# A change to a kernel

A Trainium2 kernel in raw Bass. Each change is traced through the code before it is run; then its result is given, and at the end why.

## The inputs

From the reference program:

~~~python
D_MODEL = 1024
BATCH = 1
SEQ = 256
DEPTH = 2
GRID_W = 64
CTX_LEN = 256
HEAD_DIM = 64
FOURIER_GROUPS = 4
FOURIER_GROUP_CH = 64
FOURIER_W = FOURIER_GROUPS * FOURIER_GROUP_CH
G_HEADS = 8
G_KV = 2
G_GROUP = G_HEADS // G_KV
W_HEADS = 4
W_KV = 2
W_GROUP = W_HEADS // W_KV
WINDOW = 128
Q_BLOCK = 128
N_BRANCH = 3
SPLIT_SIZES = (FOURIER_W,
               G_HEADS * HEAD_DIM, G_KV * HEAD_DIM, G_KV * HEAD_DIM,
               W_HEADS * HEAD_DIM, W_KV * HEAD_DIM, W_KV * HEAD_DIM,
               N_BRANCH * D_MODEL)
IN_W = sum(SPLIT_SIZES)
ROPE_THETA = 10000.0
N_EXPERTS = 16
CAPACITY_FACTOR = 2
EXPERT_FF = D_MODEL
EPS = 1e-6
NEG_INF = -1e30
DEPTH_2 = 1
CHUNK = 64
GLA_HEADS = 4
GLA_DK = 64
GLA_DV = 128
GLA_INNER = GLA_HEADS * GLA_DV
GLA_RANK = 16
GLA_GATE_NORM = 16.0
SSD_HEADS = 8
SSD_P = 64
SSD_N = 64
SSD_GROUPS = 2
SSD_INNER = SSD_HEADS * SSD_P
SSD_CONV_DIM = SSD_INNER + 2 * SSD_GROUPS * SSD_N
CONV_K = 3
D_MIX = GLA_INNER + SSD_INNER
def setup_inputs(seed=0):
    out = dict(first_inputs(seed))
    for name, value in second_inputs(seed + 1).items():
        if name != "x":
            out[name + "_2"] = value
    return out
def setup_inputs(seed=0):
    import zlib
    import numpy as np
    out = dict(_drawn_inputs(seed))
    spreads = {}
    factors = {'b_ada': 3.889,
     'norm1_g': 3.868,
     'q_norm_g': 8.0,
     'k_norm_g': 8.0,
     'sink': 8.0,
     'norm2_g': 2.735,
     'conv_b_2': 5.67,
     'gla_bg_f_2': 4.813,
     'gla_bg_b_2': 4.282,
     'd_skip_2': 4.48}
    for name, (base, spread) in spreads.items():
        noise = np.random.default_rng([zlib.crc32(name.encode()), seed]).standard_normal(out[name].shape)
        drawn = base * np.exp(spread * noise) if base else spread * noise
        out[name] = __import__('jax').numpy.asarray(drawn.astype(out[name].dtype))
    for name, factor in factors.items():
        out[name] = (out[name] * factor).astype(out[name].dtype)
    return out
~~~

## The kernel

This version passes the check below. Parts that the changes do not touch are left out, as marked.

~~~python
from contextlib import ExitStack
import numpy as np
import concourse.bass as bass
from concourse import mybir
F32 = mybir.dt.float32
ACT = mybir.ActivationFunctionType
ALU = mybir.AluOpType
AX = mybir.AxisListType.X
P = 128
D = 1024
KD = D // P
KH = KD // 2
SEQ = 256
TILES = 4
DEPTH = 2
# ... lines 16 to 31 left out
def constants():
    parts, at = [], 0
# ... lines 34 to 41 left out
    put("ident", np.eye(P))
# ... lines 43 to 80 left out
    def step(self, name, k=1):
# ... lines 82 to 94 left out
        before = self.holder.get(r)
# ... lines 96 to 104 left out
        self.turn.remove(r)
def stream_of(t):
    return t // 2
def build(nc: bass.Bass, A, out):
    with ExitStack() as ctx:
        def sb(name, *shape):
            return ctx.enter_context(nc.sbuf_tensor(name, [P, *shape], F32))
        class Sems:
            def __init__(self):
                self.made = {}
            def __call__(self, name):
                if name not in self.made:
                    self.made[name] = ctx.enter_context(nc.semaphore(name))
                return self.made[name]
        S = Sems()
        X = sb("x_tokens", TILES, D)
        ring = sb("weight_ring", RING, SLOT)
        const = sb("const", sum(n for _, n in CONST.values()))
        gate_rows = sb("gate_rows", 4, 512)
        row_tmp = gate_rows[:, 3, :]
        arena = sb("arena", 23552)
        vec_in = sb("vec_in", 4, P)
        vecs = sb("vecs", 4, P)
# ... lines 128 to 133 stand in the diff
        vec_rows = sb("vec_rows", 2, 3, KD)
        sinks = sb("sinks", 2, 4)
        small = sb("small", 176)
        banks = [ctx.enter_context(nc.psum_tensor(f"bank{i}", [P, 512], F32)) for i in range(2 * POOL)]
        pool_banks = {"D": banks[:POOL], "A": banks[POOL:]}
        def bank_of(pool, n):
            return pool_banks[pool][(n - 1) % POOL]
        def C(name, *dims):
            at, n = CONST[name]
            v = const[:, at:at + n]
            if len(dims) == 2:
                v = v.rearrange("p (a b) -> p a b", a=dims[0])
            return v
        def area(at, *dims):
            n = int(np.prod(dims))
            v = arena[:, at:at + n]
            if len(dims) == 2:
                v = v.rearrange("p (a b) -> p a b", a=dims[0])
            if len(dims) == 3:
                v = v.rearrange("p (a b c) -> p a b c", a=dims[0], b=dims[1])
            return v
        ident = C("ident")
# ... lines 156 to 207 left out
        for l in range(DEPTH):
# ... lines 209 to 211 left out
        for at, ap in ((0, A["norm_mix_pre_2"][0]), (8, A["norm_ffn_pre_2"][0]), (16, A["c_2"][0]), (24, A["c_ctx_2"]),
                       (32, A["b_mod_2"][0]), (80, A["conv_b_2"][0]), (86, A["gla_bg_f_2"][0]), (88, A["gla_bg_b_2"][0])):
# ... lines 214 to 217 left out
        for l in range(DEPTH):
# ... lines 219 to 234 left out
        block = ctx.enter_context(nc.Block())
# ... lines 236 to 246 left out
        def wide(r):
            return slot(r).rearrange("p (k n) -> p k n", n=D)
        def slot_view(r, width=512):
            return slot(r).rearrange("p (k n) -> p k n", n=width)
        EARLY_STEPS, LATE_STEPS = mod_steps()
        LAYERS = [
            dict(w_mod=A["w_ada"][0], b_mod=A["b_ada"], row=0),
            dict(w_mod=A["w_ada"][1], b_mod=A["b_ada"], row=1),
            dict(w_mod=A["w_mod_2"][0], b_mod=A["b_mod_2"], row=0),
# ... lines 256 to 272 left out
        cum_s = sb("ssd_prefix_sums", 514)
# ... lines 274 to 280 left out
        seg = (hT[:, 2:5, SEQ:512], hT[:, 5:8, SEQ:512])
# ... lines 282 to 318 left out
        rows2 = sb("gla_ssd_gains", 648)
# ... lines 320 to 339 left out
        def pe_block2(pe, T, next_slot, release, turn, turn_pair, bank, dense, broadcast_gate):
            due = T.step
            turn_pair(xnb)
            def rows_of(pool, r, c0, m, first=False):
                b = bank(pool)
                for k in range(KD):
                    if first and k % KH == 0:
# ... lines 347 to 397 left out
            def own_half(name, t, b, half):
                w = own_weights(name)
                for k in range(KH * half, KH * half + KH):
# ... lines 401 to 427 left out
            def row_out(h):
                for row in (h, 8 + h):
                    pe.wait_ge(S("freeA"), due("freeA"))
                    b = bank_of("A", T.n["freeA"])
                    pe.matmul(b[:, 0:258], ident[0:16, row:row + 1].to_broadcast([16, P]), cum_s[0:16, 0:258],
# ... lines 433 to 494 left out
            for g in range(2):
                for n in range(2):
                    q = 64 * g + 32 * n
                    b = bank("A")
                    pe.matmul(b[:, :], ident[q:q + 2, q:q + 1].to_broadcast([2, P]), gate_rows[q:q + 2, 2, :],
# ... lines 500 to 518 left out
            for c0 in range(0, D_FF, 512):
# ... lines 520 to 523 left out
                for blk in range(min(4, (D_FF - c0) // P)):
                    pe.wait_ge(S("freeD"), due("freeD"))
                    b = bank_of("D", T.n["freeD"])
                    for n, r in enumerate((rg, ru)):
                        for k in range(KD):
                            if c0 == 0 and blk == 0 and n == 0 and k % KH == 0:
# ... lines 530 to 559 left out
        def dve_block2(dve, T, modulate_stream):
# ... lines 561 to 570 left out
                dve.tensor_copy(x_raw[:, blk, :], b[:, 0:SEQ]).then_inc(S("freeD"), 1)
# ... lines 572 to 578 left out
                dve.tensor_scalar(xbc[:, blk, :], x_raw[:, blk, :], tap(1, 1), None, ALU.mult).then_inc(S("dve_step"), 1)
# ... lines 580 to 598 left out
            dve.tensor_scalar(dt_raw[0:16, :], b[0:16, 0:SEQ], dt_bias, None, ALU.add).then_inc(S("freeD"), 1)
# ... lines 600 to 607 left out
                dve.tensor_scalar(gates[:, n, :], b[:, 0:SEQ], vecs[:, 2, 86 + n:87 + n], None, ALU.add).then_inc(S("freeD"), 1)
# ... lines 609 to 615 left out
                dve.tensor_scalar(qc[:, blk, :], b[:, 0:SEQ], SCALE, None, ALU.mult).then_inc(S("freeD"), 1)
# ... lines 617 to 621 left out
            dve.tensor_scalar(a_rows[0:16, :], dt_rows[0:16, :], neg_a, None, ALU.mult).then_inc(S("dve_step"), 1)
# ... lines 623 to 626 left out
            dve.tensor_tensor_scan(lat[:, 1:257], a_rows[0:16, :], a_rows[0:16, :], 0.0, ALU.add, ALU.min).then_inc(S("dve_step"), 1)
            dve.wait_ge(S("dve_step"), due("dve_step"))
            dve.tensor_copy(decays[0:16, 0, :], lat[:, 1:257]).then_inc(S("dve_step"), 1)
# ... lines 630 to 633 left out
            dve.scalar_tensor_tensor(out=gates, in0=gates, scalar=0.0, in1=gate_tmp, op0=ALU.min, op1=ALU.subtract).then_inc(S("dve_step"), 1)
            dve.wait_ge(S("dve_step"), due("dve_step"))
            dve.tensor_scalar(gates, gates, 1.0 / 16.0, None, ALU.mult).then_inc(S("dve_step"), 1)
# ... lines 637 to 640 left out
                dve.tensor_tensor_scan(cum_g[:, 2 * n, 1:257], gates[:, n, :], gates[:, n, :], 0.0, ALU.add, ALU.min).then_inc(S("dve_step"), 1)
# ... lines 642 to 645 left out
                dve.tensor_copy(QD[:, blk, :], f[:, 1:257]).then_inc(S("dve_step"), 1)
# ... lines 647 to 658 left out
                dve.tensor_tensor(v[:, 0, :, :, 1, :], f1[:, :, :, 1, :], mf, ALU.subtract).then_inc(S("dve_step"), 1)
                dve.wait_ge(S("dve_step"), due("dve_step"))
                dve.tensor_tensor(v[:, 0, :, :, 0, :], mb, b0[:, :, :, 0, :], ALU.subtract).then_inc(S("dve_step"), 1)
                dve.wait_ge(S("dve_step"), due("dve_step"))
                dve.tensor_tensor(v[:, 1, :, :, 0, :], mf, f1[:, :, :, 0, :], ALU.subtract).then_inc(S("dve_step"), 1)
# ... lines 664 to 669 left out
                dve.tensor_tensor(v[:, 0], v[:, 0], qc, ALU.mult).then_inc(S("dve_step"), 1)
# ... lines 671 to 682 left out
                        dve.tensor_copy(att8[:, par, :], b[:, :]).then_inc(S("freeD"), 1)
# ... lines 684 to 689 left out
                        dve.tensor_tensor(dst, src, mask.unsqueeze(1).to_broadcast([P, 4, P]), ALU.mult).then_inc(S("freeD"), 1)
# ... lines 691 to 703 left out
                dve.tensor_tensor(QD[:, 2 * d:2 * d + 2, :], QD[:, 2 * d:2 * d + 2, :], qc, ALU.mult).then_inc(S("dve_step"), 1)
# ... lines 705 to 711 left out
                dve.tensor_tensor(bc_g[:, 0:4:3, :], tiles_[:, 0:4:3, :], C("after").unsqueeze(1).to_broadcast([P, 2, P]), ALU.mult).then_inc(S("dve_step"), 1)
# ... lines 713 to 716 left out
                dve.tensor_copy(bc_g[:, 1:3, :], tiles_[:, 1:3, :]).then_inc(S("freeD"), 1)
# ... lines 718 to 721 left out
            dve.tensor_copy(cols[:, 0:160], b[:, 0:160]).then_inc(S("freeD"), 1)
# ... lines 723 to 742 left out
                    dve.tensor_tensor(y, y, tmp, ALU.add).then_inc(S("dve_step"), 1)
# ... lines 744 to 748 left out
                dve.tensor_tensor(y, y, lev_tmp, ALU.add).then_inc(S("dve_step"), 1)
# ... lines 750 to 760 left out
                dve.tensor_scalar(iv[:, 0:n], sc[:, 0:n], 1.0 / width, EPS, ALU.mult, ALU.add).then_inc(S("dve_step"), 1)
# ... lines 762 to 764 left out
            def col(j, n):
                return cols[:, 80 * j + n:80 * j + n + 1]
            def head_weights(h):
                dve.wait_ge(S("seg_exp_ready"), due("seg_exp_ready"))
                w = W[:, h % 3, :]
                s = seg[h % 2]
                products = BC[:, h // 4, :]
                for out_, src, scalar, by in ((w[:, 0:128], s[:, 0, 0:128], col(0, h), products[:, 0:128]),
                                              (s[:, 1, 128:256], s[:, 1, 128:256], col(0, 8 + h), BC_back[:, h // 4, 0:128]),
                                              (w[:, 128:256], s[:, 0, 128:256], col(0, h), products[:, 128:256]),
                                              (w[:, 256:384], s[:, 2, 0:128], col(1, 8 + h), products[:, 256:384]),
                                              (w[:, 384:512], s[:, 1, 0:128], col(1, h), products[:, 384:512]),
                                              (s[:, 2, 128:256], s[:, 2, 128:256], col(1, 8 + h), BC_back[:, h // 4, 128:256])):
                    dve.scalar_tensor_tensor(out=out_, in0=src, scalar=scalar, in1=by, op0=ALU.mult, op1=ALU.mult).then_inc(S("dve_step"), 1)
# ... lines 779 to 788 left out
                dve.tensor_copy(o, b[:, :]).then_inc(S("freeD"), 1)
                dve.wait_ge(S("freeD"), due("freeD"))
                dve.tensor_tensor(prod2, o, o, ALU.mult).then_inc(S("dve_step"), 1)
                dve.wait_ge(S("dve_step"), due("dve_step"))
                dve.tensor_reduce(sc[:, 4 * t:4 * t + 4], prod2.rearrange("p (h v) -> p h v", h=4), AX, ALU.add).then_inc(S("dve_step"), 1)
# ... lines 794 to 802 left out
                dve.tensor_tensor(o3, o3, gla_gain.unsqueeze(1).to_broadcast([P, 4, P]), ALU.mult).then_inc(S("dve_step"), 1)
                dve.wait_ge(S("dve_step"), due("dve_step"))
                dve.tensor_tensor(o, o, silu_r[:, h - 2, :], ALU.mult).then_inc(S("dve_step"), 1)
# ... lines 806 to 810 left out
                dve.tensor_tensor(y, y, intra[:, :, own], ALU.add).then_inc(S("dve_step"), 1)
# ... lines 812 to 819 left out
                dve.tensor_tensor(o3, o3, bc(rs[:, 4 * g:4 * g + 4], P), ALU.mult).then_inc(S("dve_step"), 1)
# ... lines 821 to 834 left out
                dve.tensor_copy(oT2[:, k, :], b[:, 0:SEQ]).then_inc(S("freeD"), 1)
# ... lines 836 to 843 left out
                dve.tensor_scalar(iv[:, t:t + 1], c, 1.0 / D, iv[:, t:t + 1] if n else EPS, ALU.mult, ALU.add).then_inc(S("dve_step"), 1)
# ... lines 845 to 848 left out
                dve.tensor_tensor(Y[:, t, n * 512:n * 512 + 512], b[:, :], gate3_b[:, g, n * 512:n * 512 + 512], ALU.mult).then_inc(S("freeD"), 1)
# ... lines 850 to 887 left out
        def act_block2(act, T, square, root_tile, modulate_stream, log1p_exp_neg_abs):
# ... lines 889 to 930 left out
            for n, blk in enumerate((4, 5, 0, 1, 2, 3)):
                act.wait_ge(S("conv_ready"), due("conv_ready"))
                act.activation(xbc[:, blk, :], xbc[:, blk, :], ACT.Silu, bias=vecs[:, 2, 80 + blk:81 + blk]).then_inc(S("act_step"), 1)
# ... lines 934 to 958 left out
            def head_exp(h):
                if h > 1:
                    act.wait_ge(S("w_ready"), h - 1)
                s = seg[h % 2]
                act.wait_ge(S("fullA"), due("fullA"))
                b = bank_of("A", T.n["fullA"])
                act.activation(s[:, 0, :], b[:, 1:257], ACT.Relu, scale=-1.0, bias=cols[:, 16 + h:17 + h]).then_inc(S("act_step"), 1)
                act.wait_ge(S("act_step"), due("act_step"))
                act.activation(s[:, 1, 0:128], b[:, 129:257], ACT.Relu, scale=-1.0, bias=cols[:, 96 + h:97 + h]).then_inc(S("freeA"), 1)
# ... lines 968 to 970 left out
                act.activation(s[:, 1, 128:256], b[:, 0:128], ACT.Relu, bias=back_cols[:, h:h + 1]).then_inc(S("act_step"), 1)
                act.wait_ge(S("act_step"), due("act_step"))
                act.activation(s[:, 2, :], b[:, 0:256], ACT.Relu, bias=back_cols[:, 8 + h:9 + h]).then_inc(S("freeA"), 1)
# ... lines 974 to 1052 left out
                    act.wait_ge(S("out_ready_rows"), 2 * t + n + 1)
                    act.dma_start(out[0, t * P:t * P + P, n * 512:n * 512 + 512], X[:, t, n * 512:n * 512 + 512]).then_inc(S("out_stored"), 16)
            act.wait_ge(S("out_stored"), 64)
        rows2_loads = [(gla_gain, A["gla_norm_2"][0].partition_broadcast(P)), (ssd_gain, A["ssd_norm_2"][0].partition_broadcast(P)),
                       (skip_gain, A["d_skip_2"][0].partition_broadcast(P))]
        for at, d in ((0, "f"), (8, "b")):
            rows2_loads.append((small[at:at + 8, 100:101], A[f"dt_bias_{d}_2"][0].rearrange("(h a) -> h a", a=1)))
            rows2_loads.append((small[at:at + 8, 101:102], A[f"a_log_{d}_2"][0].rearrange("(h a) -> h a", a=1)))
        N_ROWS2 = len(rows2_loads)
        @block.tensor
        def _(pe):
            T = Tally()
            due = T.step
            def release(pool, units=1):
                for _ in range(units):
                    released.append(("full" + pool, T.n["free" + pool]))
            def release_half(mm, units):
                mm.then_inc(S("half_read"), 1)
                T.step("half_read")
                for _ in range(units):
                    released.append(("half_read", T.n["half_read"]))
            slots = Slots()
            def next_slot():
# ... lines 1076 to 1084 stand in the diff
                    pe.wait_ge(S(f"slot_landed{r0}"), due(f"slot_landed{r0}", 16))
                    r1 = next_slot()
                    pe.wait_ge(S(f"slot_landed{r1}"), due(f"slot_landed{r1}", 16))
                    for k in range(KH):
                        for half, r in ((0, r0), (1, r1)):
# ... lines 1090 to 1100 stand in the diff
                    for k in range(KD):
# ... lines 1102 to 1110 stand in the diff
            def turn_streams(src, tiles, strided=False):
                for k in range(KD):
                    pool = "DA"[k % 2]
                    pe.wait_ge(S("free" + pool), due("free" + pool))
                    b = bank_of(pool, T.n["free" + pool])
                    for t in tiles:
                        mm = turn(b[:, t * P:t * P + P], src[:, t, every8(k) if strided else slice(k * P, k * P + P)])
                        if t == tiles[-1]:
                            mm.then_inc(S("full" + pool), 1)
            def dense(pool, t, r, lhs, c0=0, c1=512, ks=KD, signal=None):
                pe.wait_ge(S("free" + pool), due("free" + pool))
                b = bank_of(pool, T.n["free" + pool])
                for k in range(ks):
                    mm = pe.matmul(b[:, 0:c1 - c0], lhs[:, k, t * P:t * P + P], slot_view(r)[:, k, c0:c1],
                                   start=(k == 0), stop=(k == ks - 1))
                mm.then_inc(S("full" + pool), 1)
                return mm
            def broadcast_gate(l, g, streams):
                for s in range(streams):
                    for n in range(2):
                        q = 64 * g + 32 * n
                        rows_ = slice(q, q + 2)
                        pe.wait_ge(S("freeD"), due("freeD"))
                        b = bank_of("D", T.n["freeD"])
                        pe.matmul(b[:, :], ident[rows_, q + s:q + s + 1].to_broadcast([2, P]), gate_rows[rows_, l, :],
# ... lines 1136 to 1272 left out
            def dense_half(b, t, r, lhs, half):
                for k in range(KH * half, KH * half + KH):
# ... lines 1275 to 1295 left out
            def spread_shifts():
                pe.wait_ge(S("shift_sums_ready"), due("shift_sums_ready"))
                b = bank("D")
                for s in range(2):
                    mm = pe.matmul(b[:, s * E:s * E + E], ident[0:2, s:s + 1].to_broadcast([2, P]), shift_sums, start=True, stop=True)
# ... lines 1301 to 1336 left out
            def broadcast_gate2(l, streams):
                for s in range(streams):
                    for n in range(2):
                        q = 64 + 32 * n
                        b = bank("A")
                        pe.matmul(b[:, :], ident[q:q + 2, q + s:q + s + 1].to_broadcast([2, P]), gate_rows[q:q + 2, l, :],
# ... lines 1343 to 1355 left out
            def attention(l, streams):
# ... lines 1357 to 1369 left out
                if -1 in LATE_STEPS[l]:
                    mod_step(*LATE_STEPS[l][-1])
# ... lines 1372 to 1378 left out
                for step, (s, t, grp) in enumerate(groups):
# ... lines 1380 to 1392 left out
                    turned = T.n["freeA"]
                    probs_turned_jobs[l, step] = turned
# ... lines 1395 to 1399 left out
                    pe.wait_ge(S("freeA"), POOL + turned)
# ... lines 1401 to 1409 left out
                    if step in LATE_STEPS[l]:
                        mod_step(*LATE_STEPS[l][step])
                return T.n["freeA"]
            def experts(l):
# ... lines 1414 to 1456 left out
                def gate_up_lone(e, half, b):
# ... lines 1458 to 1461 left out
                    for k in range(KH):
                        for n in range(2):
                            for c, r in ((64 * n, rg), (64 * n + 32, ru)):
                                mm = pe.matmul(b[c:c + R, :], xgT[1][:, KH * half + k, e, :], wide(r)[:, k, n * 512:n * 512 + 512],
                                               start=(half == 0 and k == 0), stop=(half == 1 and k == KH - 1))
# ... lines 1467 to 1471 left out
                def gate_up_both(e, half, banks_):
# ... lines 1473 to 1476 left out
                    for k in range(KH):
                        for n in range(2):
                            for c, r in ((0, rg), (64, ru)):
                                mm = pe.matmul(banks_[n][c:c + R, :], xgT[l][:, KH * half + k, e, 0:R], wide(r)[:, k, n * 512:n * 512 + 512],
                                               start=(half == 0 and k == 0), stop=(half == 1 and k == KH - 1))
                            if half == 1 and k == KH - 1:
# ... lines 1483 to 1493 left out
                def down(e):
# ... lines 1495 to 1497 left out
                    for half in range(2):
                        r = next_slot()
                        pe.wait_ge(S(f"slot_landed{r}"), due(f"slot_landed{r}", 16))
                        for k in range(KH):
                            for n in range(2):
                                mm = pe.matmul(b[64 * n:64 * n + R, :], hidT[:, KH * half + k, 0:R], wide(r)[:, k, n * 512:n * 512 + 512],
                                               start=(half == 0 and k == 0), stop=(half == 1 and k == KH - 1))
# ... lines 1505 to 1595 left out
                def broadcast_final_gain():
                    pe.wait_ge(S("final_gain_landed"), 2 * 16)
                    for q in (0, 32):
                        b = bank("A")
                        pe.matmul(b[:, :], ident[q:q + 2, q:q + 1].to_broadcast([2, P]), gate_rows[q:q + 2, 0, :],
# ... lines 1601 to 1608 left out
                late = bank("D")
                late_job = T.n["freeD"]
                pair = next_pair(0)
# ... lines 1612 to 1616 left out
                gate_up(0, 0, pair)
                for k in range(5, KD):
                    gather(l, last, k, late if k == 6 else bank("A"), "DA"[k % 2])
# ... lines 1620 to 1623 left out
                gate_up(0, 1, pair)
# ... lines 1625 to 1627 left out
                for e in range(E):
                    turned = next_bank()
                    if e + 1 < E:
                        pair = next_pair(e + 1)
                        gate_up(e + 1, 0, pair)
                    turn_hidden(e, turned)
                    if l == 0 and e == 0:
                        turn_picks(0, 0, "A")
                        turn_picks(0, 1, "A")
                        put_copied[0] = T.n["freeA"]
                        broadcast_gate2(0, 2)
                    if e + 1 < E:
                        gate_up(e + 1, 1, pair)
                    if e == 4:
                        pe.wait_ge(S("freeA"), POOL + put_copied[l])
                    if e % 4 == 0 and e:
                        pe.wait_ge(S("out_ready"), due("out_ready", 4))
                        scatter(e // 4 - 1)
                    if l and e == 6:
                        broadcast_final_gain()
                    down(e)
                    if l:
                        context_piece(e)
                pe.wait_ge(S("out_ready"), due("out_ready", 4))
                scatter(3)
                slots.drop(RING)
            pe.wait_ge(S("ident_landed"), 16)
            pe.wait_ge(S("vecs0_landed"), 16 * N_VEC0)
            pe.wait_ge(S("small_ready"), due("small_ready"))
# ... lines 1657 to 1674 stand in the diff
                experts(l)
            pe_block2(pe, T, next_slot, release, turn, turn_pair, bank, dense, broadcast_gate)
        @block.sync
        def _(sp):
            T = Tally()
            due = T.step
            slots = Slots()
            layer = [0]
            def load(*pieces):
                r, before = slots.take()
                if before is not None:
                    signal, jobs = released[before]
                    sp.wait_ge(S(signal), jobs)
                elif r >= RING:
                    signal, jobs = extra_free[layer[0], r]
                    sp.wait_ge(S(signal), jobs)
                for dst, src in pieces:
                    sp.dma_start(dst(r), src).then_inc(S(f"slot_landed{r}"), 16)
            def load_cols(w, c0, c1):
                wd = c1 - c0
                load((lambda r: slot_view(r)[:, :, 0:wd], big(w, c0, c1)))
            def load_mod_step(cur, turned):
                if cur:
                    w = LAYERS[cur[0]]["w_mod"][:, cur[1] * D:cur[1] * D + D].rearrange("(h k p) n -> h p k n", h=2, p=P)
                    for half in range(2):
                        load((lambda r: wide(r), w[half]))
# ... lines 1701 to 1704 left out
            for step in EARLY_STEPS:
                load_mod_step(*step)
            sp.wait_ge(S("gate_rows_clear"), 1)
            for l, L in enumerate(LAYERS):
                for g in range(2):
                    for n in range(2):
                        src = L["b_mod"][L["row"], (2 + 3 * g) * D + 512 * n:(2 + 3 * g) * D + 512 * n + 512]
                        q = 64 * g + 32 * n
                        sp.dma_start(gate_rows[q:q + 2, l, :], src.partition_broadcast(2)).then_inc(S("gate_bias_landed"), 16)
            for l in range(DEPTH):
# ... lines 1715 to 1722 left out
                for step in LATE_STEPS[l].values():
# ... lines 1724 to 1737 left out
                def load_gate_up(e):
                    for half in range(2):
                        for name in ("w_gate_e", "w_up_e"):
                            load((lambda r: wide(r), halves[name][e, half]))
                layer[0] = l
                slots.add(RING, 4)
                if l:
                    slots.lend(BORROWED, 5)
                slots.holder.pop(RING, None)
                load_gate_up(0)
                for e in range(E):
                    if e + 1 < E:
                        load_gate_up(e + 1)
                    for half in range(2):
                        load((lambda r: wide(r), halves["w_down_e"][e, half]))
                    if l and e == 2:
                        load_cols(A["w_in_2"][0], B_X, B_X + 512)
                    if l and e == 3:
                        load_outer()
                    if l and e == 4:
                        load_cols(A["w_in_2"][0], B_K, B_K + 256)
                    if l and e == 5:
# ... lines 1760 to 1765 stand in the diff
            due = T.step
            def norm(dst, tiles):
                for t in tiles:
                    dve.tensor_tensor_reduce(dst[:, t, :], X[:, t, :], X[:, t, :], 1.0, 0.0, ALU.mult, ALU.add,
                                             ss[:, t:t + 1]).then_inc(S("dve_step"), 1)
                    dve.wait_ge(S("dve_step"), due("dve_step"))
                n = len(tiles)
                dve.tensor_scalar(inv[:, 0:n], ss[:, 0:n], 1.0 / D, EPS, ALU.mult, ALU.add).then_inc(S("dve_step"), 1)
                dve.wait_ge(S("dve_step"), due("dve_step"))
                dve.reciprocal(inv[:, 0:n], inv[:, 0:n]).then_inc(S("inv_ready"), 1)
                dve.wait_ge(S("inv_ready"), due("inv_ready"))
                dve.wait_ge(S("rstd_ready"), due("rstd_ready"))
# ... lines 1778 to 1784 stand in the diff
                    b = bank_of("D", T.n["fullD"])
                    if cur == (0, 2):
                        dve.wait_ge(S("gate_bias_landed"), due("gate_bias_landed", 12 * 16))
                    q = 64 * (seg // 3 if seg % 3 == 2 else seg % 3)
                    g = gate_rows[q:q + 34, l if seg % 3 == 2 else 3, :]
                    if seg % 3 == 2:
                        dve.tensor_tensor(g, b[0:34, :], g, ALU.add).then_inc(S("dve_step"), 1)
                    else:
                        dve.tensor_copy(g, b[0:34, :]).then_inc(S("dve_step"), 1)
                    dve.wait_ge(S("dve_step"), due("dve_step"))
                    dve.tensor_tensor(g, b[64:98, :], g, ALU.add).then_inc(S("freeD"), 1)
                    dve.wait_ge(S("freeD"), due("freeD"))
                    if seg % 3 != 2:
                        dve.memset(flag, 0.0).then_inc(S("seg_row_ready"), 1)
# ... lines 1799 to 1811 stand in the diff
                        dve.wait_ge(S("dve_step"), due("dve_step"))
            def modulate(dst, which, streams):
                for k in range(0, KD, 2):
                    dve.wait_ge(S("fullD"), due("fullD"))
                    b = bank_of("D", T.n["fullD"])
                    for s in range(streams):
                        signal = "freeD" if s == streams - 1 else "dve_step"
                        dve.tensor_scalar(dst[:, k, s * SEQ:s * SEQ + SEQ], b[:, s * SEQ:s * SEQ + SEQ],
                                          mod_cols[:, which, 0, k, s:s + 1], mod_cols[:, which, 1, k, s:s + 1],
                                          ALU.mult, ALU.add).then_inc(S(signal), 1)
                        dve.wait_ge(S(signal), due(signal))
                    dve.memset(flag, 0.0).then_inc(S("hT_ready_dve"), 1)
                    dve.wait_ge(S("hT_ready_dve"), due("hT_ready_dve"))
            def heads_norm(l, own):
                dve.wait_ge(S(f"smalls_landed_{l}"), 16 * N_SMALL)
                spans = [(t, 0 if t in own else 8) for t in range(TILES)]
                for t, h0 in spans:
                    n = 10 - h0
                    z = Z[:, t, GQ + h0 * HD:GQ + 10 * HD]
                    sq = head_sq[:, 0:n * HD]
                    dve.tensor_tensor(sq, z, z, ALU.mult).then_inc(S("dve_step"), 1)
                    dve.wait_ge(S("dve_step"), due("dve_step"))
                    dve.tensor_reduce(head_ss[:, 10 * t + h0:10 * t + 10], sq.rearrange("p (h d) -> p h d", d=HD),
                                      AX, ALU.add).then_inc(S("dve_step"), 1)
                    dve.wait_ge(S("dve_step"), due("dve_step"))
                dve.tensor_scalar(head_inv, head_ss, 1.0 / HD, EPS, ALU.mult, ALU.add).then_inc(S("dve_step"), 1)
# ... lines 1838 to 1847 left out
                        dve.tensor_tensor(z3, z3, rs, ALU.mult).then_inc(S("dve_step"), 1)
                        dve.wait_ge(S("dve_step"), due("dve_step"))
                        dve.tensor_tensor(z3, z3, qk_gain[:, l, which, :].unsqueeze(1).to_broadcast([P, n, HD]), ALU.mult).then_inc(S("dve_step"), 1)
# ... lines 1851 to 1858 left out
                    dve.tensor_tensor(d, x, c, ALU.mult).then_inc(S("dve_step"), 1)
                    dve.wait_ge(S("dve_step"), due("dve_step"))
                dve.tensor_tensor(x0, tmp[0], tmp[1], ALU.subtract).then_inc(S("dve_step"), 1)
                dve.wait_ge(S("dve_step"), due("dve_step"))
                dve.tensor_tensor(x1, tmp[2], tmp[3], ALU.add).then_inc(S("dve_step"), 1)
# ... lines 1864 to 1867 left out
                dve.tensor_copy(qT[:, 0:4, t * P:t * P + P], b[:, :].rearrange("p (j i) -> p j i", i=P)).then_inc(S("freeD"), 1)
# ... lines 1869 to 1875 left out
            def attention(l, streams):
# ... lines 1877 to 1902 left out
                for step, (s, t, grp) in enumerate(groups):
# ... lines 1904 to 1913 left out
                    if step - 1 in LATE_STEPS[l]:
                        mod_step(*LATE_STEPS[l][step - 1])
# ... lines 1916 to 1919 left out
                if len(groups) - 1 in LATE_STEPS[l]:
                    mod_step(*LATE_STEPS[l][len(groups) - 1])
                dve.wait_ge(S("fullA"), probs_turned_jobs[l, len(groups) - 1])
            def mixer(l):
                own = range(TILES) if l == 0 else range(2)
                def take_z(u, tiles=(0, 2)):
                    for t in tiles:
# ... lines 1927 to 1933 left out
                        elif u:
# ... lines 1935 to 2105 left out
            def choose(s):
# ... lines 2107 to 2113 left out
                for _ in range(CAP // 8):
# ... lines 2115 to 2360 left out
                    take_last_scatter()
            dve.memset(small[:, :], 0.0).then_inc(S("dve_step"), 1)
            dve.wait_ge(S("dve_step"), due("dve_step"))
            dve.memset(w_router_pad[:, 2 * KD * E:], 0.0).then_inc(S("router_pad_clear"), 1)
            dve.wait_ge(S("router_pad_clear"), due("router_pad_clear"))
            for _ in range(POOL):
                dve.memset(flag, 0.0).then_inc(S("freeD"), 1)
                dve.wait_ge(S("freeD"), due("freeD"))
            dve.memset(gate_rows[:, :, :], 0.0).then_inc(S("gate_rows_clear"), 1)
            dve.wait_ge(S("gate_rows_clear"), due("gate_rows_clear"))
            dve.memset(ones, 1.0).then_inc(S("small_ready"), 1)
            dve.wait_ge(S("small_ready"), due("small_ready"))
            dve.memset(silu_pad[:, :], 0.0).then_inc(S("small_ready_a"), 1)
            dve.wait_ge(S("small_ready_a"), due("small_ready_a"))
            dve.wait_ge(S("fullD"), due("fullD"))
            b = bank_of("D", T.n["fullD"])
            dve.tensor_copy(vecs[:, 0, 0:VEC_ROWS[0]], b[:, 0:VEC_ROWS[0]]).then_inc(S("freeD"), 1)
            dve.wait_ge(S("freeD"), due("freeD"))
            dve.memset(flag, 0.0).then_inc(S("vecs0_ready"), 1)
            dve.wait_ge(S("vecs0_ready"), due("vecs0_ready"))
            for t in range(0, TILES, 2):
                dve.wait_ge(S("ctx_landed" if t else "x_landed"), 16)
                start_tile(t)
# ... lines 2384 to 2390 stand in the diff
                signal = "freeD" if v == 3 else "dve_step"
                dve.tensor_copy(vecs[:, v, 0:VEC_ROWS[v]], b[:, v * P:v * P + VEC_ROWS[v]]).then_inc(S(signal), 1)
                dve.wait_ge(S(signal), due(signal))
# ... lines 2394 to 2400 stand in the diff
                mixer(l)
                experts(l)
            dve_block2(dve, T, modulate_stream)
        @block.scalar
        def _(act):
            T = Tally()
            due = T.step
            def norm(n):
                act.wait_ge(S("inv_ready"), due("inv_ready"))
                act.activation(rstd[:, 0:n], inv[:, 0:n], ACT.Sqrt).then_inc(S("rstd_ready"), 1)
                act.wait_ge(S("rstd_ready"), due("rstd_ready"))
            def heads_norm():
                act.wait_ge(S("inv_ready"), due("inv_ready"))
                act.activation(head_rstd, head_inv, ACT.Sqrt).then_inc(S("rstd_ready"), 1)
                act.wait_ge(S("rstd_ready"), due("rstd_ready"))
            def modulate(dst, which, streams):
                for k in range(1, KD, 2):
                    act.wait_ge(S("fullA"), due("fullA"))
                    b = bank_of("A", T.n["fullA"])
                    for s in range(streams):
                        signal = "freeA" if s == streams - 1 else "act_step"
                        act.activation(dst[:, k, s * SEQ:s * SEQ + SEQ], b[:, s * SEQ:s * SEQ + SEQ], ACT.Identity,
                                       scale=mod_cols[:, which, 0, k, s:s + 1], bias=mod_cols[:, which, 1, k, s:s + 1]).then_inc(S(signal), 1)
# ... lines 2424 to 2426 left out
            def attention(l, streams):
                groups = [(t // 2, t, grp) for t in range(2 * streams) for grp in range(3)]
                def exponentiate(step, s, t, grp):
# ... lines 2430 to 2432 left out
                    for h in range(4):
                        signal = "exp_ready" if h == 3 and grp < 2 else "act_step"
                        act.activation(probs[:, h, 0:nk], probs[:, h, 0:nk], ACT.Exp, bias=neg[:, h:h + 1],
# ... lines 2436 to 2473 left out
            def mixer(l):
# ... lines 2475 to 2482 left out
                def take_z(u):
                    for t in range(1, TILES, 2):
# ... lines 2485 to 2491 left out
                        elif u:
# ... lines 2493 to 2543 left out
            def modulate_stream(which, s, dst, odd=1):
                for i in range(2):
                    act.wait_ge(S("fullA"), due("fullA"))
                    b = bank_of("A", T.n["fullA"])
                    for j in range(2):
# ... lines 2549 to 2551 left out
                        act.activation(dst[:, k, at:at + SEQ], b[:, j * SEQ:j * SEQ + SEQ], ACT.Identity,
                                       scale=mod_cols[:, which, 0, k, s:s + 1], bias=mod_cols[:, which, 1, k, s:s + 1]).then_inc(S(signal), 1)
# ... lines 2554 to 2561 left out
            def log1p_exp_neg_abs(dst, src):
# ... lines 2563 to 2566 left out
                act.activation(dst, dst, ACT.Ln, bias=ones[0:dst.shape[0], :]).then_inc(S("act_step"), 1)
# ... lines 2568 to 2585 left out
            def modulate_tokens(l, s):
                for i in (1, 3):
                    act.wait_ge(S("fullA"), due("fullA"))
                    b = bank_of("A", T.n["fullA"])
                    for j in range(2):
                        k = 4 * (i // 2) + 1 + 2 * j
                        signal = "freeA" if j else "act_step"
                        act.activation(h2T[l][s][:, k, :], b[:, j * SEQ:j * SEQ + SEQ], ACT.Identity,
                                       scale=mod_cols[:, 2 * l + 1, 0, k, s:s + 1], bias=zero).then_inc(S(signal), 1)
# ... lines 2595 to 2601 left out
            def take_gathered(l, s, ks):
                for k in ks:
                    act.wait_ge(S("fullA"), due("fullA"))
                    b = bank_of("A", T.n["fullA"])
                    act.activation(xgT[l][:, k, :, CAP * s:CAP * s + CAP], b[:, :].rearrange("p (e c) -> p e c", c=CAP),
                                   ACT.Identity, scale=mod_cols[:, 2 * l + 1, 0, k, s:s + 1], bias=mod_cols[:, 2 * l + 1, 1, k, s:s + 1]).then_inc(S("freeA"), 1)
                    act.wait_ge(S("freeA"), due("freeA"))
            def experts(l):
# ... lines 2610 to 2617 left out
                def scale_rows(s):
                    for t in (2 * s, 2 * s + 1):
                        act.activation(xn2[:, t, :], X[:, t, :], ACT.Identity, scale=rstd[:, t:t + 1], bias=zero).then_inc(S("gather_rows_ready"), 1)
# ... lines 2621 to 2664 left out
                def context_takes(e):
# ... lines 2666 to 2679 left out
                    if e == 3:
                        act.wait_ge(S("block2_rows_landed"), 16 * N_ROWS2)
                        b = take_bank()
                        act.activation(dt_raw_c[0:16, :], b[0:16, 0:SEQ], ACT.Identity, bias=dt_bias).then_inc(S("act_step"), 1)
# ... lines 2684 to 2689 left out
                    if e == 4:
                        for blk in range(2):
                            context_copy(kc_c[:, blk, :], take_bank()[:, 0:SEQ])
                        for d in range(2):
                            b = take_bank()
                            for blk in range(2):
                                n = 2 * d + blk
                                signal = "freeA" if blk else "act_step"
                                act.activation(gates_c[:, n, :], b[:, blk * SEQ:blk * SEQ + SEQ], ACT.Identity,
                                               bias=vecs[:, 2, 86 + n:87 + n]).then_inc(S(signal), 1)
# ... lines 2700 to 2705 left out
                    if e == 5:
# ... lines 2707 to 2709 left out
                        for blk in range(6):
                            act.activation(xbc_c[:, blk, :], xbc_c[:, blk, :], ACT.Silu, bias=vecs[:, 2, 80 + blk:81 + blk]).then_inc(S("act_step"), 1)
# ... lines 2712 to 2799 left out
            for _ in range(POOL):
# ... lines 2801 to 2823 left out
            for l in range(DEPTH):
# ... lines 2825 to 2845 left out
~~~

## The check

Each version is built for the chip and then run in the instruction-level simulator with its race detector on. The run must end, and the outputs must be finite and agree with the reference within bounds. A version can fail by a data race, a semaphore race, a deadlock, NaN or inf, wrong values, a read of memory that it has not written, or a refusal by the build. The simulator fills memory that was never written with NaN and refuses most reads of bytes that still belong to an earlier tile.

## Change 1, to the kernel above

~~~diff
--- before.py
+++ after.py
@@ -128,6 +128,7 @@
         silu_pad = sb("silu_c", 78)
         silu_c = silu_pad[:, 0:48].rearrange("p (l k s) -> p l k s", l=3, k=KD)
         mod_cols = sb("mod_cols", 3 * 2, 2, KD, 2)
+        mod_turned = sb("mod_turned", 2, 2, KD)
         w_router_pad = sb("w_router", 2 * KD * E + E)
         w_router = w_router_pad[:, 0:2 * KD * E].rearrange("p (l k e) -> p l k e", l=2, k=KD)
         qk_gain = sb("qk_gain", 2, 2, HD)
@@ -1076,9 +1077,10 @@
                 return slots.take()[0]
             def turn(dst, src):
                 return pe.transpose(dst, src, ident[0:src.shape[0], 0:src.shape[0]])
-            def mod_step(cur, turned):
+            def mod_step(cur, turned, late=True):
                 if cur:
                     l, seg = cur
+                    by_partition = late and seg % 3 != 2 and not (l < DEPTH and seg > 2)
                     pe.wait_ge(S("freeD"), due("freeD"))
                     b = bank_of("D", T.n["freeD"])
                     r0 = next_slot()
@@ -1090,11 +1092,14 @@
                             for n in range(2):
                                 at = 64 * half + 32 * n
                                 col = 2 * (KD * l + KH * half + k)
-                                mm = pe.matmul(b[at:at + 32, :], silu_pad[:, col:col + 32], wide(r)[:, k, n * 512:n * 512 + 512],
+                                row = wide(r)[:, k, n * 512:n * 512 + 512]
+                                if by_partition:
+                                    row = wide(r)[:, k, :].rearrange("q (k p) -> q p k", p=P)[:, 64 * n:64 * n + 64, :]
+                                mm = pe.matmul(b[at:at + 32, :], silu_pad[:, col:col + 32], row,
                                                start=(k == 0), stop=(k == KH - 1))
                     mm.then_inc(S("fullD"), 1)
                     release("D", 2)
-                if turned:
+                if turned and not late:
                     pe.wait_ge(S("seg_row_ready"), due("seg_row_ready"))
                     pe.wait_ge(S("freeD"), due("freeD"))
                     b = bank_of("D", T.n["freeD"])
@@ -1102,9 +1107,7 @@
                         for n in range(2):
                             base = 64 * (turned[1] % 3)
                             q, pair = slice(base, base + 34), slice(base + 32 * n, base + 32 * n + 2)
-                            if turned[0] < DEPTH and turned[1] > 2:
-                                mm = pe.matmul(b[64 * n:64 * n + 64, 2 * k:2 * k + 2], row_tmp[q, k:512:KD], ident[q, pair], start=True, stop=True)
-                            elif k // KH == n:
+                            if k // KH == n:
                                 at = (k % KH) * P
                                 mm = pe.matmul(b[:, 2 * k:2 * k + 2], row_tmp[q, at:at + P], ident[q, pair], start=True, stop=True)
                     mm.then_inc(S("fullD"), 1)
@@ -1657,18 +1660,18 @@
             b = bank("D")
             turn(b[:, 0:VEC_ROWS[0]], vec_in[0:VEC_ROWS[0], 0, :]).then_inc(S("fullD"), 1)
             pe.wait_ge(S("silu_c_ready"), due("silu_c_ready", 2))
-            mod_step(*EARLY_STEPS[0])
+            mod_step(*EARLY_STEPS[0], late=False)
             pe.wait_ge(S("vecs_landed"), 16 * (N_VEC - N_VEC0))
             b = bank("D")
             for v in range(1, 4):
                 mm = turn(b[:, v * P:v * P + VEC_ROWS[v]], vec_in[0:VEC_ROWS[v], v, :])
             mm.then_inc(S("fullD"), 1)
-            mod_step(*EARLY_STEPS[1])
+            mod_step(*EARLY_STEPS[1], late=False)
             turn_half(xn, 0, "A", 1)
             pe.wait_ge(S("silu_c_ready"), due("silu_c_ready", 4))
-            mod_step(*EARLY_STEPS[2])
+            mod_step(*EARLY_STEPS[2], late=False)
             turn_half(xn, 1, "A", 1)
-            mod_step(*EARLY_STEPS[3])
+            mod_step(*EARLY_STEPS[3], late=False)
             pe.wait_ge(S("router_pad_clear"), 1)
             for l in range(DEPTH):
                 mixer(l)
@@ -1760,6 +1763,20 @@
                         load_cols(A["w_in_2"][0], B_V, B_V + 512)
                 slots.drop(RING)
             load_block2(sp, load, load_cols, load_outer, T)
+        @block.gpsimd
+        def _(pool):
+            rows_ready = 2
+            for l in range(DEPTH):
+                for _, turned in LATE_STEPS[l].values():
+                    if turned:
+                        rows_ready += 1
+                        at = turned[1] % 3
+                        pool.wait_ge(S("seg_row_ready"), rows_ready)
+                        for n in range(2):
+                            for s in range(2):
+                                q = 64 * at + 32 * n + s
+                                pool.dma_start(mod_turned[64 * n:64 * n + 64, at, s, :],
+                                               row_tmp[q:q + 1, :].rearrange("o (p k) -> o p k", k=KD)).then_inc(S(f"row_turned{at}"), 16)
         @block.vector
         def _(dve):
             T = Tally()
@@ -1778,7 +1795,7 @@
                 for t in tiles:
                     dve.tensor_scalar(dst[:, t, :], X[:, t, :], rstd[:, t:t + 1], None, ALU.mult).then_inc(S("xn_ready"), 1)
                     dve.wait_ge(S("xn_ready"), due("xn_ready"))
-            def mod_step(cur, turned):
+            def mod_step(cur, turned, late=True):
                 if cur:
                     l, seg = cur
                     dve.wait_ge(S("fullD"), due("fullD"))
@@ -1799,13 +1816,18 @@
                         dve.wait_ge(S("seg_row_ready"), due("seg_row_ready"))
                 if turned:
                     l, seg = turned
-                    dve.wait_ge(S("fullD"), due("fullD"))
-                    b = bank_of("D", T.n["fullD"])
                     col = mod_cols[:, 2 * l + seg // 3, 1 - seg % 3, :, :]
                     by_row = l < DEPTH and seg > 2
                     bias = (vec_rows[:, l, seg - 2, :] if by_row else vecs[:, l, 32 + 8 * seg:40 + 8 * seg]).unsqueeze(2).to_broadcast([P, KD, 2])
-                    dve.tensor_tensor(col, b[:, 0:16].rearrange("p (k s) -> p k s", s=2), bias, ALU.add).then_inc(S("freeD"), 1)
-                    dve.wait_ge(S("freeD"), due("freeD"))
+                    if late:
+                        dve.wait_ge(S(f"row_turned{seg % 3}"), due(f"row_turned{seg % 3}", 4 * 16))
+                        dve.tensor_tensor(col, mod_turned[:, seg % 3, :, :].rearrange("p s k -> p k s"), bias, ALU.add).then_inc(S("dve_step"), 1)
+                        dve.wait_ge(S("dve_step"), due("dve_step"))
+                    else:
+                        dve.wait_ge(S("fullD"), due("fullD"))
+                        b = bank_of("D", T.n["fullD"])
+                        dve.tensor_tensor(col, b[:, 0:16].rearrange("p (k s) -> p k s", s=2), bias, ALU.add).then_inc(S("freeD"), 1)
+                        dve.wait_ge(S("freeD"), due("freeD"))
                     if seg % 3 == 1:
                         gain = (vec_rows[:, l, 0, :] if by_row else vecs[:, l, 8 * (seg // 3):8 * (seg // 3) + 8]).unsqueeze(2).to_broadcast([P, KD, 2])
                         dve.scalar_tensor_tensor(out=col, in0=col, scalar=1.0, in1=gain, op0=ALU.add, op1=ALU.mult).then_inc(S("dve_step"), 1)
@@ -2384,7 +2406,7 @@
                 start_tile(t + 1)
                 finish_tile(t)
                 finish_tile(t + 1)
-            mod_step(*EARLY_STEPS[0])
+            mod_step(*EARLY_STEPS[0], late=False)
             dve.wait_ge(S("fullD"), due("fullD"))
             b = bank_of("D", T.n["fullD"])
             for v in range(1, 4):
@@ -2394,7 +2416,7 @@
             dve.memset(flag, 0.0).then_inc(S("vecs_ready"), 1)
             dve.wait_ge(S("vecs_ready"), due("vecs_ready"))
             for step in EARLY_STEPS[1:]:
-                mod_step(*step)
+                mod_step(*step, late=False)
             dve.memset(flag, 0.0).then_inc(S("mod_cols_ready"), 1)
             dve.wait_ge(S("mod_cols_ready"), due("mod_cols_ready"))
             for l in range(DEPTH):
~~~

### Trace

1. Hunks in order.
 - A new SBUF tensor `mod_turned` of [128, 2, 2, 8] F32, 128 bytes per partition.
 - PE `mod_step` gains `late=True`, a `by_partition` view of the moving weights, and does the turning matmuls only when not late; its strided branch is gone.
 - The four early PE calls pass `late=False`.
 - A new `@block.gpsimd` waits on `seg_row_ready` and issues four SBUF-to-SBUF DMAs per late row, into `mod_turned`, on `row_turned0` or `row_turned1`.
 - DVE `mod_step` takes a late row from `mod_turned` instead of a D bank; its early calls pass `late=False`.

2. Does the moved layout give the same numbers? `b[at:at + 32, :]` holds rows 64*half + 32*n + s, with s = 0, 1 as the useful rows. DVE copies `b[0:34, :]` and adds `b[64:98, :]`, so stream s and half n sit in `row_tmp` row 64*(seg % 3) + 32n + s. Pool reads `q = 64 * at + 32 * n + s`, so for at=1, n=1, s=1 it reads row 97, the last of 64..97. The rows agree.

3. Columns, case `by_partition`: the view "q (k p) -> q p k" with p=128 is [128, 128, 8], cut to [128, 64, 8] by 64n..64n+63. Output column 8p'+k is channel 128k + 64n + p'. Pool's "o (p k) -> o p k" puts it at partition 64n+p', index k, which is channel 128k + partition. First trip n=0, p'=0, k=0: channel 0. Middle n=0, p'=63, k=3: 384+63. Last n=1, p'=63, k=7: 896+127 = 1023. The early turn read `row_tmp[q, at:at + P]`, the same order, and the `vecs` bias is added to both. Equal.

4. Columns, case l < DEPTH and seg > 2: the removed branch read `row_tmp[q, k:512:KD]`, so partition 64n+p' took element 8p'+k. The DMA takes exactly that element from a row in natural order, because `by_partition` is false there. Could a row be made early in natural order yet be turned late in permuted form? That needs an early `cur` with seg 0 or 1, or with seg 3 or 4 of layer 2, whose turn is late. `mod_steps()` is left out; the start value `rows_ready = 2` fits two early turned rows, which first use of layer 0 needs as its shift and scale. An early (0, 3) would be harmless, being natural either way. Nothing printed shows the harmful mix.

5. Operands. The moving view has free dims 64 (step 1) and 8 (step 128), 512 columns, partitions in dim 0, all inside one slot row. The output is [32, 512] F32 in one bank, as before. `silu_pad` columns reach 2*23 + 32 = 78, its width. Whether the builder insists on equal free rank between output [32, 512] and moving [128, 64, 8] is not printed; element counts match. The same residue hangs on the DMA: destination [64, 8], source [1, 64, 8], 512 elements each.

6. Is the DMA source pattern legal? The Trainium skill's DMA page warns that an SBUF-side pattern takes partitions from dim 0 only and that later steps stay in that row. Here the source has dim 0 of one partition and later dims 64 and 8 inside 512 elements of that row. The destination has 64 partitions in dim 0 and eight contiguous floats. Neither leaves its tensor, and no element is named twice. F32 to F32 on gpsimd needs no cast. The form respects the rule.

7. Does Pool read a finished row? DVE does `dve.tensor_tensor(g, b[64:98, :], g, ALU.add).then_inc(S("freeD"), 1)`, waits on it, and only then runs the memset that increments `seg_row_ready`. The first late row is awaited with 3, the next with 4, and so on in `LATE_STEPS[l].values()` order, the order `load_mod_step` also uses. The removed PE waits counted one per turned row as well, two of them early. The threshold corresponds to the row provided rows are made in the order they are turned, as the PE counting needed too.

8. Can a later `cur` overwrite a row that a DMA still reads? In DVE `mod_step` the `cur` part comes before the `turned` part. A step whose `cur` and `turned` shared seg % 3 would write that row before waiting for its DMA. In the earlier version the same step could have replaced the row before the PE turn: DVE writes g, then awaits a turn that needs bank and row signals, and the PE turn follows the `cur` matmuls DVE consumes. Nothing would hold the old data for certain, and wrong columns could follow, so such a step is hard to reconcile with the stated pass. For alternating rows, the turn of the older row ends with `dve.wait_ge(S(f"row_turned{seg % 3}"), due(f"row_turned{seg % 3}", 4 * 16))`, ahead of the next same-index `cur` on that engine.

9. Can a new DMA overwrite `mod_turned[:, at]` while DVE reads it? The reader increments `dve_step` and DVE waits at once. The next same-at row gets its `seg_row_ready` afterwards, and Pool issues only then. This also answers the semaphore question: four DMAs share `row_turned0`, but the wait is for all 64, then 128, and no member of the second four is issued before the first 64 have been awaited. The skill's DMA page says that only the full count means all data landed; that is what is waited for. Partial counts are never used.

10. Bytes written before read: n in 0, 1 fills partitions 0..63 and 64..127, s in 0, 1 fills both streams, and k fills 8. All 16 floats per partition of that at are covered by the four DMAs.

11. Removed bank work. A late PE turn no longer waits `freeD` nor increments `fullD`; a late DVE turn no longer waits `fullD` nor increments `freeD`. Each late row removes one of each, and banks come from the tallies on both sides. `release("D", 2)` and `late_job = T.n["freeD"]` follow the PE tally. The early steps keep both halves. Neither side drifts by a bank.

12. Could it hang? DVE waits for Pool; Pool waits only for a `seg_row_ready` that DVE issued earlier. PE no longer takes part. Attention plays key -1 and then every step on DVE, the last after the loop, so every late turned row has its DMAs and its wait. No cycle appears.

13. Readers of `mod_cols`: the add and the optional gain are each followed by a wait on `dve_step`, before DVE goes on to the norms whose results feed PE and then ACT. The operands are [128, 8, 2] in SBUF, all starting at partition 0, and the output does not alias the input.

14. Weighing. No certain fault emerged. The riskiest new access is Pool's read of `row_tmp` beside later DVE writes, closed by the `row_turned` wait of 64. Remaining doubt: unseen step lists, and the builder's view of the unequal ranks in step 5. The forecast is a pass.

Verdict before the run: it passes the check (chance of passing: 77 in 100).

### Result

The version passed the check. It also gave the right result on a Trainium2 chip.

## Why change 1 passed

A near version failed with a semaphore race:

~~~text
SemaphoreRace: DVE (I-7106) waits for semaphore $169 row_turned >= 64, which can be met by Pool (I-6649) (incremented it to 16), Pool (I-6650) (incremented it to 32), Pool (I-6651) (incremented it to 48), Pool (I-6652) (incremented it to 64) and also by Pool (I-6654) (incremented it to 80), Pool (I-6655) (incremented it to 96), Pool (I-6656) (incremented it to 112), Pool (I-6657) (incremented it to 128): on hardware the wait may pass after either.
~~~

From that version to this one:

~~~diff
--- before.py
+++ after.py
@@ -1777,5 +1777,5 @@
                                 q = 64 * at + 32 * n + s
                                 pool.dma_start(mod_turned[64 * n:64 * n + 64, at, s, :],
-                                               row_tmp[q:q + 1, :].rearrange("o (p k) -> o p k", k=KD)).then_inc(S("row_turned"), 16)
+                                               row_tmp[q:q + 1, :].rearrange("o (p k) -> o p k", k=KD)).then_inc(S(f"row_turned{at}"), 16)
         @block.vector
         def _(dve):
@@ -1821,5 +1821,5 @@
                     bias = (vec_rows[:, l, seg - 2, :] if by_row else vecs[:, l, 32 + 8 * seg:40 + 8 * seg]).unsqueeze(2).to_broadcast([P, KD, 2])
                     if late:
-                        dve.wait_ge(S("row_turned"), due("row_turned", 4 * 16))
+                        dve.wait_ge(S(f"row_turned{seg % 3}"), due(f"row_turned{seg % 3}", 4 * 16))
                         dve.tensor_tensor(col, mod_turned[:, seg % 3, :, :].rearrange("p s k -> p k s"), bias, ALU.add).then_inc(S("dve_step"), 1)
                         dve.wait_ge(S("dve_step"), due("dve_step"))
~~~

The easiest place to break was the completion count of the Pool DMAs. DVE's `mod_step` does its `cur` part before its `turned` part, so it can raise `seg_row_ready` for a new row and only then wait for the DMAs of the older one. Pool waits on `seg_row_ready` alone, so it may issue the new row's four DMAs while the older four are in flight.

The near version put both rows on one semaphore, `row_turned`. Its message shows DVE I-7106 waiting for 64, which I-6649 to I-6652 or increments from I-6654 to I-6657 can meet. The rule comes from the message and agrees with the Trainium skill's page on DMA: two DMAs in flight on one semaphore can satisfy a wait before the earlier one has landed.

Here the name is `f"row_turned{at}"`, matched by DVE's `f"row_turned{seg % 3}"`. A row of the other index counts elsewhere. Provided that the indices of successive rows alternate and that each row is turned no later than in the step that makes the next row, a row of the same index is made only after DVE has passed the earlier 64, so its four increments cannot fill that wait. The second wait asks for 128. `LATE_STEPS` is left out, so the alternation of indices and the order of the turns rest on the result.

The trace in hindsight. Step 9 decided it: it asked whether four DMAs of a later row could meet the wait for 64, and closed it with the per-index semaphore and the DVE wait. It did not set out why one shared name would fail, which the near run shows. One claim is false: step 13 says that the output does not alias the input, which holds for the add, but the optional gain is `dve.scalar_tensor_tensor(out=col, in0=col, ...)` and writes its own input in place. That line is unchanged and each element replaces itself, so the verdict is not touched. Recounted: 4 times 16 is 64, then 128; row 64 + 32 + 1 is 97; 2*23 + 32 is 78. Steps 4 and 8 rested on the left-out `mod_steps()`, and step 13 partly on left-out readers. The pass settles the doubt of step 5 about the [64, 8] moving view and the DMA shapes, and shows no overwrite of `row_tmp` in this run.

To carry over. When a DMA replaces a matmul hand-over and the producer can make the next row before the consumer waits for the last, check that each increment which a wait does not count is on another semaphore, or is ordered after that wait or after the increments that the wait counts.
